# A change to a kernel

A Trainium2 kernel in raw Bass. Each change is traced through the code before it is run; then its result is given, and at the end why.

## The inputs

From the reference program:

~~~python
D_MODEL = 1024
BATCH = 1
SEQ = 512
DEPTH = 2
DEC_BATCH = 8
DEC_SEQ = 16
PAST_LEN = 512
CHUNK = 64
N_AB = (DEPTH + 1) // 2
N_ATT = DEPTH // 2
D_A = D_MODEL // 2
HEAD_A = 64
H_A = D_A // HEAD_A
DECAY_LORA = 64
AAA_LORA = 64
GATE_LORA = 128
A_COLS = 3 * D_A + DECAY_LORA + AAA_LORA + GATE_LORA
LNX_EPS = 64e-5
D_B = D_MODEL - D_A
GROUP_CH = 16
N_GROUPS = D_B // GROUP_CH
P_STATE = 64
AB_COLS = A_COLS + D_B
HEAD_DIM = 64
N_HEADS = D_MODEL // HEAD_DIM
N_KV = 4
GQ = N_HEADS // N_KV
WINDOW = 128
WIN_CHUNKS = WINDOW // CHUNK
WIN_BUF = min(WINDOW, PAST_LEN)
QKV_COLS = (N_HEADS + 2 * N_KV) * HEAD_DIM
SCALE = HEAD_DIM ** -0.5
D_FF = 4 * D_MODEL
RMS_EPS = 1e-6
kernel_name = 'hybrid_rwkv7_s5_swa_stream_step'
~~~

The reference program's inputs, by name, type and shape:

~~~text
x_prompt: float32 [1, 512, 1024]
x_sample: float32 [8, 16, 1024]
state_rwkv: float32 [1, 8, 8, 64, 64]
state_shift: float32 [1, 8, 1792]
state_ssm_re: float32 [1, 8, 32, 64]
state_ssm_im: float32 [1, 8, 32, 64]
cache_k: float32 [1, 8, 128, 4, 64]
cache_v: float32 [1, 8, 128, 4, 64]
norm_mix: float32 [2, 1024]
norm_ffn: float32 [2, 1024]
ab_w_in: float32 [1, 1024, 2304]
ab_mu: float32 [1, 1792]
rwkv_w0: float32 [1, 512]
rwkv_w2: float32 [1, 64, 512]
rwkv_a0: float32 [1, 512]
rwkv_a2: float32 [1, 64, 512]
rwkv_g2: float32 [1, 128, 512]
rwkv_k_k: float32 [1, 512]
rwkv_k_a: float32 [1, 512]
rwkv_r_k: float32 [1, 8, 64]
rwkv_lnx_w: float32 [1, 512]
rwkv_lnx_b: float32 [1, 512]
s5_lam_re: float32 [1, 32, 64]
s5_lam_im: float32 [1, 32, 64]
s5_log_dt: float32 [1, 32]
s5_b_re: float32 [1, 32, 64, 16]
s5_b_im: float32 [1, 32, 64, 16]
s5_c_re: float32 [1, 32, 16, 64]
s5_c_im: float32 [1, 32, 16, 64]
s5_d: float32 [1, 512]
s5_w_glu: float32 [1, 512, 512]
ab_w_out: float32 [1, 1024, 1024]
att_w_qkv: float32 [1, 1024, 1536]
att_q_norm: float32 [1, 64]
att_k_norm: float32 [1, 64]
att_sinks: float32 [1, 16]
att_w_out: float32 [1, 1024, 1024]
ffn_w1: float32 [2, 1024, 4096]
ffn_w2: float32 [2, 4096, 1024]
~~~

## The kernel

This version passes the check below. Parts that the changes do not touch are left out, as marked.

~~~python
from contextlib import ExitStack
import concourse.bass as bass
from concourse import mybir
F32 = mybir.dt.float32
F32R = mybir.dt.float32r
ALU = mybir.AluOpType
ACT = mybir.ActivationFunctionType
AX = mybir.AxisListType
P = 128
D = 1024
KT = D // P
NP_TOK, NB, ST = 512, 8, 16
T = NP_TOK + NB * ST
HALF = T // 2
# ... lines 15 to 17 left out
CH = 64
NCH = NP_TOK // CH
# ... lines 20 to 28 left out
KEYS = 80
# ... lines 30 to 41 left out
UNITS, KV_UNITS, N_EARLY = 20, 5, 15
# ... lines 43 to 60 left out
def hybrid_step(nc, xT, w, prm, cst, shift, w2a2, g2, wglu, bc5, h05, s0, ckT, cv, cko, cvo,
                y, o_shift, o_srw, o_prw, o_s5p, o_s5s, o_kv, o_ck, o_cv):
    with ExitStack() as ctx:
        def sb(name, shape, dt=F32, c=ctx):
            return c.enter_context(nc.sbuf_tensor(name, shape, dt))
        PS = ctx.enter_context(nc.psum_tensor("PS", [P, 8, 512], F32))
        X = sb("X", [P, KT, T])
# ... lines 68 to 70 left out
        SC = sb("SC", [P, 4, T])
# ... lines 72 to 98 left out
        XHB, XLB = [hb_flat[:, a * KT * T:(a + 1) * KT * T].rearrange("p (k t) -> p k t", k=KT) for a in range(2)]
# ... lines 100 to 145 left out
        with ExitStack() as c7:
# ... lines 147 to 149 left out
            KSA = sb("KSA", [P, 2, NB, KEYS], F32, c7)
            Q = sb("Q", [P, 8, T], F32, c7)
            KR = sb("KR", [P, 2, T], F32, c7)
            VP = sb("VP", [P, 2, CH + T], F32, c7)
            KD = sb("KD", [P, 4, NP_TOK], F32, c7)
            sb("REST", [P, 2 * KT * T - 8 * T - 2 * T - 2 * (CH + T) - 4 * NP_TOK], F32, c7)
            KSB = sb("KSB", [P, 1, NB, KEYS], F32, c7)
# ... lines 157 to 177 left out
        def KS(kv):
            return KSA[:, kv % 2] if kv < 3 else KSB[:, 0]
        def ee(i):
            return (EEA if i < N_EARLY else EEB)[:, i % 2]
        def o_tiles(i, x):
            kv, t = i // KV_UNITS, i % KV_UNITS
            return PS[:, 7, 0:256].rearrange("p (a q) -> p a q", a=2), x[:, 2 * kv:2 * kv + 2, t * P:(t + 1) * P]
# ... lines 185 to 236 left out
        unit_evac = sem("unit_evac")
# ... lines 238 to 242 left out
        dve_seq, act_seq = sem("dve_seq"), sem("act_seq")
# ... lines 244 to 283 left out
        sc_done, sm_sub, sm_exp, sm_p = sem("sc_done"), sem("sm_sub"), sem("sm_exp"), sem("sm_p")
# ... lines 285 to 295 left out
        stages, at = {}, 0
# ... lines 297 to 299 left out
            at += n
        assert at == SLOTS
        def unit0(name):
            return 2 * stages[name][0]
        def end_unit(name):
            return 2 * sum(stages[name])
        NORM_UNIT = {1: lambda k: unit0("out") + k + 1, 2: lambda k: unit0("dn03") + k + 1,
                     3: lambda k: unit0("ao") + k + 1}
        NORM_AT = {0: 0, 1: 2, 2: 3, 3: 4}
        GROUPS = [(0, 1), (2, 3), (4,)]
        BANK = [0, 2, 4]
        LEVELS = [5, 5, 3]
        LV_PAIR = sum(LEVELS)
        TOK_ORDER, TOK_BANK = [4, 0, 1, 2, 3], [4, 5, 4, 5, 4]
        NST = NCH - 1
        G_HI, G_LO, G_SUMS, G_DONE, G_ADDED = 44, 12, 32, 24, 20
        def his(l, g, n):
            return G_HI * g + (FF_GROUPS * G_HI * l + n)
        def los(l, g, n):
            return G_LO * g + (FF_GROUPS * G_LO * l + n)
        def sums(l, g, n):
            return G_SUMS * g + (FF_GROUPS * G_SUMS * l + n)
        def done(l, g, n):
            return G_DONE * g + (FF_GROUPS * G_DONE * l + n)
        def added(l, g, n):
            return G_ADDED * g + (FF_GROUPS * G_ADDED * l + n)
        UNIT_HI = [(0, 3), (7, 10), (14, 20), (28, 31)]
        SUMS_HI = [(18, 19, 20, 25), (26, 27, 28, 36), (37, 38, 39, 40), (41, 42, 43, 44)]
        UNIT_SUMS = [(0, 1), (4, 5), (8, 12), (19, 20)]
        SUMS_AT = [(10, 11, 12, 16), (17, 18, 19, 24), (25, 26, 27, 28), (29, 30, 31, 32)]
        PAIR_LO, SUMS_LO = [1, 2, 4, 6], [(3, 5), (7, 8), (9, 10), (11, 12)]
        def place(t):
            return (t // 2, t % 2, 2) if t < 4 else (2, 0, 1)
        def gm_at(t, hh, a):
            g, i, n = place(t)
            return 1024 * g + 256 * (hh * n + i) + 64 * a
        def tt_at(t, a, hh):
            g, i, n = place(t)
            return 512 * g + 256 * i + 128 * a + 64 * hh
        def xm_at(t, hh):
            g, i, n = place(t)
            return 256 * g + 128 * i + 64 * hh
        def turned(t, hh, l, c):
            return c ^ hh if l < LEVELS[place(t)[0]] else c
        def group_tokens(ap2d, g):
            t0, n = GROUPS[g][0], len(GROUPS[g])
            return ap2d[:, t0 * P:(t0 + n) * P].rearrange("p (i c k) -> p i c k", c=2, k=64)
        def group_banks(g, at):
            n = len(GROUPS[g])
            return PS[:, BANK[g]:BANK[g] + 2, at:at + 64 * n].rearrange("p c (i k) -> p i c k", k=64)
        def wa_bank(p, low):
            return 4 if p == 0 else 6
        LN_AT = 272
        def kk_at(p):
            return 0 if p == 0 else 256
        def kk_back_bank(p):
            return 4 if p == 0 else 6
        def bonus_bank(p):
            return 2 if p == 0 else 6
        def ln_bank(p):
            return 4 if p == NPAIR - 1 else 6
        def active(l):
            return [g for g in range(3) if LEVELS[g] > l]
        def lvn(p, l, g):
            return p * LV_PAIR + sum(len(active(m)) for m in range(l)) + active(l).index(g)
        @block.sync
        def _(sp):
            sp.dma_start(PR[:, :], prm).then_inc(params_in, 16)
            sp.dma_start(X[:, 0], xT[:, 0]).then_inc(x_in[0], 16)
            sp.dma_start(WR[:, 0], w[0]).then_inc(w_in[0], 16)
            for k in range(1, KT):
                sp.dma_start(X[:, k], xT[:, k]).then_inc(x_in[k], 16)
            sp.dma_start(CS[:, 0:2 * P], cst[:, 0:2 * P]).then_inc(ones_in, 16)
            sp.dma_start(WR[:, 1], w[1]).then_inc(w_in[1], 16)
            sp.dma_start(CS[:, 2 * P:C_RST], cst[:, 2 * P:C_RST]).then_inc(cst_in, 16)
            def load(i):
                for r in range(2):
                    sp.wait_ge(w_split, 4 * i + (2 * r - 2))
                    sp.dma_start(WR[:, r], w[bass.ds(2 * i + r, 1)].rearrange("a p c -> p (a c)")).then_inc(w_in[r], 16)
            def load_in(n):
                sp.wait_ge(w_split, 2 * n - 2)
                sp.dma_start(WR[:, n % 2], w[n]).then_inc(w_in[n % 2], 16)
            def toeplitz(j5):
                sp.wait_ge(gs5_evac, j5 + 1)
                sp.dma_start(GD[j5], GS5).then_inc(gd_out, 16)
                sp.wait_ge(gd_out, 16 * (j5 + 1))
                if j5 > 0:
                    sp.wait_ge(y5_done, j5)
                rows = GD[j5].rearrange("(g c) x -> c g x", c=16)
                for n in range(L5):
                    sp.dma_start(TOE[16 * (7 - n):16 * (8 - n), :, 16 * n:P], rows[:, :, 0:P - 16 * n]).then_inc(toe_in, 16)
            load_in(2)
            load_in(3)
            load_in(4)
            load_in(5)
            toeplitz(0)
            load_in(6)
            load_in(7)
            toeplitz(1)
            toeplitz(2)
# ... lines 400 to 510 left out
        def _(pe):
# ... lines 512 to 555 left out
            def slot(name, i, u, xh, xl, kt, first=None, between=None):
# ... lines 557 to 561 left out
                for j in range(2):
# ... lines 563 to 565 left out
                    elif bank < 4:
# ... lines 567 to 590 left out
            def s5_transposes(j5):
# ... lines 592 to 601 left out
            def s5_ends(j5):
# ... lines 603 to 611 left out
            def s5_kernel(j5):
# ... lines 613 to 618 left out
                                  CL(j5)[:, ri, j, 0:L5].rearrange("p t c -> p (t c)"), start=(ri == 0), stop=(ri == 1))
                last.then_inc(g5_done, 1)
            def s5_y(j5, j):
                if j == 0:
                    pe.wait_ge(toe_in, 16 * L5 * (j5 + 1))
                    pe.wait_ge(hs_ready, j5 + 1)
                    if j5 > 0:
                        pe.wait_ge(g_out, j5)
                for g in range(2):
                    q, out = slice(64 * g, 64 * g + 64), PS[:, 6 + g, j * NC5:(j + 1) * NC5]
                    mm(out, TOE[:, 2 * j + g], UC[:, j5, 4 * g + j], start=True, stop=False)
                    for ri in range(2):
                        last = mm(out, CL(j5)[q, ri, j, 1:1 + L5].rearrange("p t c -> p (t c)"), HS[q, ri, j],
                                  start=False, stop=(ri == 1))
                if j == 3:
                    last.then_inc(y5_done, 1)
            def glu(j, h, ks=range(4)):
                if j == 0 and h == 0:
                    pe.wait_ge(glu_w_in, 16)
                    pe.wait_ge(b_ready, 2)
                if j == 0 and h == 0:
                    for k in range(4):
                        pe.wait_ge(y_relayout[k], 16 * 8)
                if h == 1:
                    pe.wait_ge(glu_tanh, 2 * j + 1)
                for k in ks:
                    last = mm(PS[:, 7, 0:HALF], WG[:, k, j * P:(j + 1) * P],
                              UF[:, k, 4 * h:4 * h + 4, :].rearrange("p t c -> p (t c)"), start=(k == 0), stop=(k == 3))
                if ks[-1] == 3:
                    last.then_inc(glu_done, 1)
            def halves(bank, a, x):
                for h in range(2):
                    last = mm(PS[:, bank + h, 0:HALF], a, x[:, h * HALF:(h + 1) * HALF], start=True, stop=True)
                return last
            def wa(p, low):
                if p == 0 and low == 0:
                    pe.wait_ge(lora_act, 2)
                    pe.wait_ge(lowrank_in, 16)
                    pe.wait_ge(gs5_evac, 4)
                    pe.wait_ge(xs_evac, 8)
                if p == 0 and low == 1:
                    pe.wait_ge(wa_act, 1)
                if p == 1 and low == 0:
                    pe.wait_ge(u0_ready, 1)
                if p > 1 and low == 0:
                    pe.wait_ge(ln_sq, p - 1)
                if p > 0 and low == 1:
                    pe.wait_ge(wa_act, 2 * p + 1)
                r = slice(64 * low, 64 * low + 64)
                halves(wa_bank(p, low), W2[r, p * P:(p + 1) * P], TL[r, 0]).then_inc(wa_done, 1)
            S5_AT = {(7, 3): (s5_transposes, 0), (7, 27): (s5_ends, 0), (8, 12): (s5_kernel, 0), (8, 48): (s5_transposes, 1),
                     (9, 45): (s5_ends, 1), (10, 33): (s5_kernel, 1), (12, 9): (s5_transposes, 2), (12, 18): (s5_ends, 2),
                     (13, 39): (s5_kernel, 2), (14, 18): (s5_transposes, 3), (14, 39): (s5_ends, 3), (15, 30): (s5_kernel, 3)}
            for j5, at in enumerate(((10, 21), (13, 15), (15, 15), (17, 6))):
                for j in range(4):
                    S5_AT[at[0], at[1] + 9 * j] = (s5_y, j5, j)
            S5_AT[LORA_AT[0]], S5_AT[LORA_AT[1]] = (wa, 0, 0), (wa, 0, 1)
            def beside(i):
                def part(n):
                    at = (2 * i + (n - 1) // 48, (n - 1) % 48 + 1)
                    if at in S5_AT:
                        step, *what = S5_AT[at]
                        step(*what)
                return part
            def kk(p):
                pe.wait_ge(kk_sq, p + 1)
                if p == 0:
                    pe.wait_ge(wa_act, 2)
                for t in range(5):
                    last = mm(PS[:, 5, kk_at(p) + 2 * t:kk_at(p) + 2 * t + 2], TP[:, 4, t * P:(t + 1) * P], BD[:, 0:P:64],
                              start=True, stop=True)
                last.then_inc(kk_sum, 1)
            def kk_back(p):
                pe.wait_ge(kk_inv, p + 1)
                if p > 0:
                    pe.wait_ge(wa_act, 2 * p + 2)
                for t in range(5):
                    last = mm(PS[:, kk_back_bank(p) + t // 4, (t % 4) * P:(t % 4 + 1) * P], TP[:, 4, t * P:(t + 1) * P], IDN,
                              start=True, stop=True)
                last.then_inc(kk_spread, 1)
            def ln_mean(p):
                if p + 1 < NPAIR:
                    pe.wait_ge(u0_ready, p + 2)
                pe.wait_ge(o_ready, p + 1)
                halves(ln_bank(p), CEN, LO(p)).then_inc(ln_sum, 1)
            def ln_squares(p):
                pe.wait_ge(ln_sq, p + 1)
                for t in range(5):
                    last = mm(PS[:, 5, LN_AT + 2 * t:LN_AT + 2 * t + 2], LO(p)[:, t * P:(t + 1) * P], BD[:, 0:P:64],
                              start=True, stop=True)
                last.then_inc(ln_sum, 1)
            def ln_back(p):
                pe.wait_ge(ln_inv, p + 1)
                pe.wait_ge(*((b_ready, p + 3) if p + 2 < NPAIR else (ln_sq, p + 1)))
                for t in range(5):
                    last = mm(PS[:, ln_bank(p) + t // 4, (t % 4) * P:(t % 4 + 1) * P], LS[:, t * P:(t + 1) * P], IDN,
                              start=True, stop=True)
                last.then_inc(ln_spread, 1)
            def gate(p):
                pe.wait_ge(ln_scaled, p + 1)
                pe.wait_ge(lowrank_in, 32)
                halves(ln_bank(p), G2[:, p * P:(p + 1) * P], TL[:, 1]).then_inc(ln_sum, 1)
            def bonus(p):
# ... lines 722 to 732 left out
            def chain(p, c):
# ... lines 734 to 736 left out
                for hh in range(2):
                    last = mm(PS[half(hh), 6, (c % 2) * CH:(c % 2 + 1) * CH], GH[half(hh), 0, c], SG[half(hh), c], start=True, stop=True)
                last.then_inc(st_done, 1)
            def outputs(p):
# ... lines 741 to 744 left out
                for c in range(NCH):
                    for hh in range(2):
                        mm(PS[half(hh), 6 + c // 5, (c % 5) * CH:(c % 5 + 1) * CH], SG[half(hh), c],
                           RT(p)[half(hh), c * CH:(c + 1) * CH], start=True, stop=True)
# ... lines 749 to 942 left out
            def middle(p):
# ... lines 944 to 959 left out
                if nxt:
                    kk(p + 1)
# ... lines 962 to 980 left out
                tile_gh(p, 1)
                sample_h(p)
                if nxt:
                    bonus(p + 1)
                outputs_in(p)
                sample_end(p)
            def rwkv():
                kk(0)
                kk_back(0)
                bonus(0)
                for p in range(NPAIR):
                    front(p)
                    middle(p)
                    end(p)
                for c in range(1, NCH):
                    chain(NPAIR - 1, c)
                outputs(NPAIR - 1)
                ln_mean(NPAIR - 1)
            def key_sums(n):
                for m in range(2 if n == 48 else 0):
                    pe.wait_ge(qk_sq, m + 1)
                    halves(4 + 2 * m, BD, SC[:, m]).then_inc(qk_sum, 1)
            def value_rows(lo, hi):
                pe.wait_ge(unit_evac, unit0("qkv") + 4)
                pe.wait_ge(kv_ready, 1)
                pe.wait_ge(qk_rms, 2)
                for n in range(lo, hi):
                    if n >= 4:
                        pe.wait_ge(vw_ready, n - 3)
                    for i in range(2):
                        if n < NCH:
                            last = tr(PS[:, 4 + n % 4, i * P:(i + 1) * P], VP[:, i, n * CH:n * CH + P], IDN)
                        else:
                            a = CH + NP_TOK + (n - NCH) * ST
                            last = tr(PS[0:ST, 4 + n % 4, i * P:(i + 1) * P], VP[:, i, a:a + ST], IDN)
                    last.then_inc(vw_tr, 1)
            def query_sums(p):
                pe.wait_ge(qk_sq, 2 * p + 4)
                for m in range(2):
                    for t in range(5):
                        at = 10 * m + 2 * t
                        last = mm(PS[:, 2, at:at + 2], SC[:, m, t * P:(t + 1) * P], BD[:, 0:P:64], start=True, stop=True)
                last.then_inc(qk_sum, 1)
            def query_back(p):
                pe.wait_ge(qk_inv, 2 * p + 2)
                if p < 3:
                    pe.wait_ge(unit_evac, unit0("qkv") + 2 * p + 7)
                for a in range(2):
                    last = mm(PS[:, 0 if p < 3 else 3, a * P:(a + 1) * P], SPL[:, a * P:(a + 1) * P], IDN, start=True, stop=True)
                last.then_inc(qk_spread, 1)
            def scores(i):
                kv, t = i // KV_UNITS, i % KV_UNITS
                if i == 0:
                    pe.wait_ge(vw_ready, NCH + NB)
                    pe.wait_ge(kv_ready, 2)
                else:
                    pe.wait_ge(sm_exp, i)
                if t < 4:
                    pe.wait_ge(unit_evac, unit0("qkv") + 2 * kv + 6)
                    for c in range(2):
                        n = 2 * t + c
                        for g in range(4):
                            half, t2 = g % 2, g // 2
                            r = slice(64 * half, 64 * half + 64)
                            q = Q[r, 2 * kv + t2, n * CH:(n + 1) * CH]
                            if n == 0:
                                last = mm(PS[0:64, 4 + half, t2 * P + 64:t2 * P + P], q, KD[r, kv, 0:CH],
                                          start=True, stop=True)
                            else:
                                last = mm(PS[64 * c:64 * c + 64, 4 + half, t2 * P:(t2 + 1) * P], q,
                                          KD[r, kv, (n - 1) * CH:(n + 1) * CH], start=True, stop=True)
                else:
                    pe.wait_ge(qs_ready, kv + 1)
                    pe.wait_ge(ks_ready, kv + 1)
                    pe.wait_ge(ks_in, 16 * max(kv + 1, 2))
                    for b in range(NB):
                        for half in range(2):
                            r = slice(64 * half, 64 * half + 64)
                            last = mm(PS[32 * (b % 4):32 * (b % 4) + 32, 4 + half, (b // 4) * KEYS:(b // 4 + 1) * KEYS],
                                      QS[r, kv, b], KS(kv)[r, b], start=True, stop=True)
                last.then_inc(sc_done, 1)
            def transposes(i):
                kk = P if i % KV_UNITS < 4 else KEYS
                pe.wait_ge(sm_p, i + 1)
                if i >= 1:
                    pe.wait_ge(pt_ready, i)
                for g in range(4):
                    last = tr(PS[0:kk, 6, g * P:(g + 1) * P], ee(i)[:, g * kk:(g + 1) * kk], IDN)
                last.then_inc(pt_tr, 1)
            def values(i):
                kv, t = i // KV_UNITS, i % KV_UNITS
                pe.wait_ge(pt_ready, i + 1)
                if i >= 1:
                    pe.wait_ge(o_lo, i)
                if t < 4:
                    for c in range(2):
                        for half in range(2):
                            out = PS[64 * half:64 * half + 64, 7, 0:256].rearrange("p (a c q) -> p a c q", a=2, c=2)
                            g = 4 * (i % 2) + 2 * half
                            last = mm(out[:, :, c], VW[:, 2 * t + c, kv * 64:kv * 64 + 64],
                                      PT[:, g:g + 2, c * 64:c * 64 + 64], start=True, stop=True)
                else:
                    pe.wait_ge(cache_in, 16)
                    for b in range(NB):
                        for half in range(2):
                            out = PS[64 * half:64 * half + 64, 7, 0:256].rearrange("p (a b q) -> p a b q", a=2, b=NB)
                            last = mm(out[:, :, b], VS[0:KEYS, b, kv * 64:kv * 64 + 64],
                                      PT[0:KEYS, 4 * (i % 2) + 2 * half + b // 4, 32 * (b % 4):32 * (b % 4) + 32],
                                      start=True, stop=True)
                last.then_inc(pv_done, 1)
            def attend(i):
                if i >= 3:
                    values(i - 3)
                if i >= 2:
                    transposes(i - 2)
                scores(i)
            def gap(p, n):
                if n == 48:
                    pe.wait_ge(qk_rms, p + 3)
                if n not in GAPS:
                    return
                q = KV_UNITS * p + GAPS.index(n)
                if n == GAPS[0]:
                    query_sums(p)
                if n == GAPS[3]:
                    query_back(p)
                if n == GAPS[4]:
                    pe.wait_ge(qs_ready, p + 1)
                if q > 0:
                    attend(q - 1)
            def ao_part(j, ks):
# ... lines 1112 to 1115 left out
                for k in ks:
                    pe.wait_ge(o_lo, KV_UNITS * (k // 2 + 1))
# ... lines 1118 to 1161 left out
            def up_slot(l, g, i):
# ... lines 1163 to 1165 left out
                for j in range(2):
# ... lines 1167 to 1171 left out
                    elif j == 0 and i == 1:
                        pe.wait_ge(unit_evac, 16 * g + 2 * (at - 1))
                    elif j == 0:
# ... lines 1175 to 1183 left out
            def down_slot(l, g, s):
# ... lines 1185 to 1195 left out
                def bank_free(n):
                    if s == 3 and n == P4:
                        pe.wait_ge(unit_evac, 16 * g + 2 * at)
                    elif s == 3 and n > P4:
                        pe.wait_ge(x_added, added(l, g, 5 * s + n - P4))
                    elif s > 1 and n == 0:
                        pe.wait_ge(unit_evac, 16 * g + 2 * (at - 1))
                    elif s > 0 and 0 < n < 6:
                        pe.wait_ge(x_added, added(l, g, 5 * (s - 1) + n))
                    elif s > 0 and n == 6:
# ... lines 1206 to 1250 left out
        def _(act):
# ... lines 1252 to 1257 left out
            def norm_high(L, k):
                xh = XHB if L == 0 else XH
                if L == 0:
                    if k == 0:
                        act.wait_ge(params_in, 16)
                        fn(S5[:, 0], prm_cols("ldt"), ACT.Exp).then_inc(s5_fn, 1)
# ... lines 1264 to 1292 left out
            def s5_scalars():
                act.wait_ge(s5_arg, 1)
                fn(S5[:, 4], S5[:, 2], ACT.Exp)
                fn(S5[:, 10], S5[:, 2], ACT.Exp, scale=float(L5))
# ... lines 1297 to 1400 left out
            def decays(p):
                act.wait_ge(cs_ready, p + 1)
                fn(TP[:, 0], TP[:, 0], ACT.Exp)
                o(fn(TP[:, 2], TP[:, 1], ACT.Exp))
                fn(TP[:, 1], TP[:, 1], ACT.Exp, scale=-1.0).then_inc(decay_exp, 1)
            def level_t(p, l):
                for g in active(l):
# ... lines 1408 to 1410 left out
                    if l + 1 < LEVELS[g]:
                        fn(tv[:, 0], PS[:, BANK[g]:BANK[g] + 2, 0:64 * n].rearrange("p h (i k) -> p i h k", k=64), ACT.Copy)
                        ps = PS[:, BANK[g], 256:256 + P * n].rearrange("p (i h k) -> p i h k", h=2, k=64)
                    else:
                        ps = PS[:, BANK[g]:BANK[g] + 2, 256:256 + 64 * n].rearrange("p h (i k) -> p i h k", k=64)
                    fn(tv[:, 1], ps, ACT.Copy).then_inc(tt_ready, 1)
# ... lines 1417 to 1551 left out
                fn(halves(4 * (i % 2) + 2), h2(SC[:, 1]), ACT.Square).then_inc(h_hi, 1)
                fn(h_part(0, i, B21, 2), SC[:, 1], ACT.Square).then_inc(h_hi, 1)
                act.wait_ge(sums_ready, sums(l, g, t0 + 1))
                fn(h_part(0, i, T3), PS[:, 4 * (i % 2) + 1, 0:HALF], ACT.Copy).then_inc(h_hi, 1)
                act.wait_ge(sums_ready, sums(l, g, t0 + 3))
                fn(h_part(0, i, T2, 2), SC[:, 3], ACT.Copy).then_inc(h_hi, 1)
            def ff_group(l, g, L=None):
                for i in range(N_FF):
                    up_even(l, g, i)
                    if i == 2:
                        sums_high(l, g, 0, (0, 1, 2))
                    up_odd(l, g, i)
                    if i == 2:
                        sums_high(l, g, 0, (3,))
                        sums_high(l, g, 1, (0, 1, 2))
                sums_high(l, g, 1, (3,))
                for s in range(N_FF):
                    if s in (1, 2):
                        sums_high(l, g, s + 1, range(4))
                    if L is not None and s > 0:
                        for k in (2 * s - 2, 2 * s - 1):
                            norm_high(L, k)
                if L is not None:
                    for k in (KT - 2, KT - 1):
                        norm_high(L, k)
            def mlp(l, n):
                with act.Fori(0, n) as g:
                    ff_group(l, g)
            def square(m):
                u0, t = unit0("qkv"), NORM_TILES[m]
                act.wait_ge(unit_evac, u0 + QKV_TILES.index(t) + 1)
                if m >= 2:
                    act.wait_ge(qk_sum, m - 1 if m < 4 else (m + 2) // 2)
                fn(SC[:, m % 2], Q[:, t] if t < 8 else KR[:, t - 8], ACT.Square).then_inc(qk_sq, 1)
            def key_root(m):
                act.wait_ge(qk_sum, m + 1)
                fn(h2(SC[:, 2 + m]), halves(4 + 2 * m), ACT.Sqrt, bias=prm_col("eps"), scale=1.0 / 64).then_inc(qk_rms, 1)
            def query_root(p):
                act.wait_ge(qk_sum, p + 3)
                if p > 0:
                    act.wait_ge(qk_inv, 2 * p)
                fn(KN[:, :], PS[:, 2, 0:20], ACT.Sqrt, bias=prm_col("eps_q")).then_inc(qk_rms, 1)
            def value_rows(lo, hi):
                for n in range(lo, hi):
                    act.wait_ge(vw_tr, n + 1)
                    if n < NCH:
                        fn(VW[:, n], PS[:, 4 + n % 4, 0:256], ACT.Copy).then_inc(vw_ready, 1)
                    else:
                        fn(VS[CH:KEYS, n - NCH], PS[0:ST, 4 + n % 4, 0:256], ACT.Copy).then_inc(vw_ready, 1)
            def exps(i):
                kv, t = i // KV_UNITS, i % KV_UNITS
                kk = P if t < 4 else KEYS
                sm = [SM[:, i % 2, a, 0:4] for a in range(6)]
                act.wait_ge(sm_sub, i + 1)
                if i >= 2:
                    act.wait_ge(pt_tr, i - 1)
                fn(sm[3], sm[2], ACT.Exp)
                for g in range(4):
                    c = 10 * (g % 2) + 2 * t + g // 2
                    last = fn(ee(i)[:, g * kk:(g + 1) * kk], PS[:, 4 + g // 2, (g % 2) * kk:(g % 2 + 1) * kk], ACT.Exp,
                              bias=sm[1][:, g:g + 1], scale=RQ[:, kv, c:c + 1] if t < 4 else 1.0, accum_out=sm[4][:, g:g + 1])
                last.then_inc(sm_exp, 1)
            def transposed(i):
                kk, g = P if i % KV_UNITS < 4 else KEYS, 4 * (i % 2)
                act.wait_ge(pt_tr, i + 1)
                if i == 0:
                    act.wait_ge(stored, 16 * 7)
                if i >= 2:
                    act.wait_ge(pv_done, i - 1)
                fn(PT[0:kk, g:g + 4].rearrange("p g q -> p (g q)"), PS[0:kk, 6, :], ACT.Copy).then_inc(pt_ready, 1)
            def out_high(i):
                act.wait_ge(pv_done, i + 1)
                ps, dst = o_tiles(i, XHB)
                fn(dst, ps, ACT.Copy).then_inc(o_hi, 1)
            def cached_keys(kv):
                act.dma_start(KS(kv)[:, :, 0:CH], ckT[:, kv]).then_inc(ks_in, 16)
            def qkv_attention():
                square(0)
                square(1)
                act.wait_ge(x_spilled, 16 * (KT - 1))
                act.wait_ge(xn_lo, 4 * KT)
                act.dma_start(VS[0:CH, :, :], cv).then_inc(cache_in, 16)
                cached_keys(0)
                cached_keys(1)
                key_root(0)
                key_root(1)
                value_rows(0, NCH)
                square(2)
                value_rows(NCH, NCH + NB)
                act.wait_ge(qk_ready, 2)
                act.dma_start(o_kv[:, 0], KR[:, :, T - 256:T]).then_inc(stored, 16)
                act.dma_start(o_kv[:, 1], VP[:, :, CH + T - 256:CH + T]).then_inc(stored, 16)
                square(3)
                for q in range(UNITS + 1):
                    p, n = q // KV_UNITS, q % KV_UNITS
                    if n == 0 and p < 4:
                        query_root(p)
                    if q >= 4:
                        out_high(q - 4)
                    if q >= 3:
                        transposed(q - 3)
                    if n == 4 and p < 3:
                        square(5 + 2 * p)
                    if q >= 1:
                        exps(q - 1)
                    if n == 2 and p < 3:
                        square(4 + 2 * p)
                    if q == 6:
                        cached_keys(2)
                    if q == 15:
# ... lines 1662 to 1689 left out
        def _(dve):
# ... lines 1691 to 1708 left out
            def evac_in(u):
                dve.wait_ge(unit_done, u + 1)
                tile, bank = IN_TILES[u], {2: 6, 3: 4}.get(u, 2 * (u % 2))
                ps, c0 = [PS[:, bank, 0:HALF], PS[:, bank + 1, 0:HALF]], NP_TOK - HALF
                if tile < A_TILES:
                    tt(Z[:, tile, 1:1 + HALF], ps[0], RSTD[:, 0:HALF], M)
                    tt(Z[:, tile, 1 + HALF:1 + NP_TOK], ps[1][:, 0:c0], RSTD[:, HALF:NP_TOK], M)
                    zs = Z[:, tile, 1 + NP_TOK:ZW].rearrange("p (b t) -> p b t", b=NB)
                    last = tt(zs[:, :, 1:1 + ST], ps[1][:, c0:HALF].rearrange("p (b t) -> p b t", b=NB),
                              RSTD[:, NP_TOK:T].rearrange("p (b t) -> p b t", b=NB), M)
                else:
                    uf, c5 = UF[:, tile - A_TILES], HALF // L5
                    tt(uf[:, :, 0:c5], ps[0].rearrange("p (c t) -> p t c", t=L5),
                       RSTD[:, 0:HALF].rearrange("p (c t) -> p t c", t=L5), M)
                    tt(uf[:, :, c5:NCP], ps[1][:, 0:c0].rearrange("p (c t) -> p t c", t=L5),
                       RSTD[:, HALF:NP_TOK].rearrange("p (c t) -> p t c", t=L5), M)
                    us, rs = [x.rearrange("p (b h t) -> p h t b", h=2, t=L5) for x in (ps[1][:, c0:HALF], RSTD[:, NP_TOK:T])]
# ... lines 1726 to 1850 left out
            def s5_kernel(j5):
# ... lines 1852 to 1971 left out
            def reads_in(p):
# ... lines 1973 to 1979 left out
                v.tensor_copy(PEND[:, p % 2, 0:NCH], T3[:, CH - 1:NP_TOK:CH])
# ... lines 1981 to 2003 left out
            def in_stage(steps):
# ... lines 2005 to 2032 left out
                s5_kernel(0)
# ... lines 2034 to 2042 left out
                s5_kernel(1)
# ... lines 2044 to 2051 left out
                s5_kernel(2)
# ... lines 2053 to 2058 left out
                s5_kernel(3)
# ... lines 2060 to 2147 left out
            def chain(p, c):
                dve.wait_ge(st_done, p * NST + c)
                stt(SG[:, c + 1], PS[:, 6, (c % 2) * CH:(c % 2 + 1) * CH], PEND[:, p % 2, c:c + 1], GH[:, 1, c], M, A).then_inc(st_ready, 1)
# ... lines 2151 to 2274 left out
            def up_pair(l, g, i):
# ... lines 2276 to 2278 left out
                b12, t1, t2, t4 = SC[:, 2, HALF:T], SC[:, 2, 0:HALF], SC[:, 3, 0:HALF], SC[:, 3, HALF:T]
# ... lines 2280 to 2303 left out
                tt(t2, b22, t1, S_).then_inc(sums_ready, 1)
                dve.wait_ge(sums_ready, sums(l, g, UNIT_SUMS[i][1] + 2))
                tt(t4, t2, b21, S_).then_inc(sums_ready, 1)
# ... lines 2307 to 2313 left out
            def add_products(l, g, s, L=None):
                u = unit0(f"dn{l}0") + 2 * s
                quarters = X[:, 2 * s:2 * s + 2].rearrange("p k (h t) -> p (k h) t", h=2)
                def add(n, to, count):
# ... lines 2318 to 2325 left out
                    ps = PS[:, product_bank(s, n), 0:HALF]
                    if count == 1:
                        return tt(to, ps, to, A)
                    return tt(to, ps.unsqueeze(1).broadcast_to((P, count, HALF)), to, A)
# ... lines 2330 to 2357 left out
                        norm_low(L, NORM_AT[L], k)
            def mlp(l, n):
                with dve.Fori(0, n) as g:
                    ff_group(l, g)
            def key_norm(m):
                dve.wait_ge(qk_rms, m + 1)
                r = SC[:, 2 + m]
                o(v.reciprocal(r, r))
                stt(KR[:, m], KR[:, m], prm_col("kn"), r, M, M).then_inc(qk_ready, 1)
            def query_inv(p):
                dve.wait_ge(qk_rms, p + 3)
                v.reciprocal(RQ[:, p], KN[:, :]).then_inc(qk_inv, 1)
            def spread_in(p):
                dve.wait_ge(qk_inv, 2 * p + 1)
                if p > 0:
                    dve.wait_ge(qk_spread, p)
                tt(SPL.rearrange("p (a h c) -> p a h c", a=2, h=2),
                   RQ[:, p].rearrange("p (a t h) -> p a t h", a=2, h=2)[:, :, 4].unsqueeze(3).broadcast_to((P, 2, 2, 64)),
                   prm_cols("qrow").unsqueeze(1).unsqueeze(1).broadcast_to((P, 2, 2, 64)), M).then_inc(qk_inv, 1)
            def qkv_evac(j):
                u0, tile = unit0("qkv"), QKV_TILES[j]
                dve.wait_ge(unit_done, u0 + j + 1)
                dst = Q[:, tile] if tile < 8 else (KR[:, tile - 8] if tile < 10 else VP[:, tile - 10, CH:CH + T])
                tt(h2(dst), halves(2 * (j % 2)), h2(RSTD), M).then_inc(unit_evac, 1)
            def dup_keys():
                dve.wait_ge(qk_ready, 2)
                for kv in range(4):
                    i, src = kv // 2, slice(64 * (kv % 2), 64 * (kv % 2) + 64)
                    for half in range(2):
                        last = ts(KD[64 * half:64 * half + 64, kv], KR[src, i, 0:NP_TOK],
                                  prm_col("qn")[src], None, M)
                last.then_inc(kv_ready, 1)
            def new_keys(kv):
                if kv == 2:
                    dve.wait_ge(sc_done, KV_UNITS)
                if kv == 3:
                    dve.wait_ge(unit_done, end_unit("qkv"))
                for half in range(2):
                    last = v.tensor_copy(KS(kv)[64 * half:64 * half + 64, :, CH:KEYS],
                                         KR[64 * (kv % 2):64 * (kv % 2) + 64, kv // 2, NP_TOK:T].rearrange("p (b t) -> p b t", b=NB))
                last.then_inc(ks_ready, 1)
            def sample_queries(p):
                dve.wait_ge(qk_spread, p + 1)
                tt(QSV[:, p].rearrange("p b a t -> p a b t"),
                   Q[:, 2 * p:2 * p + 2, NP_TOK:T].rearrange("p a (b t) -> p a b t", b=NB),
                   PS[:, 0 if p < 3 else 3, 0:256].rearrange("p (a b t) -> p a b t", a=2, b=NB), M).then_inc(qs_ready, 1)
            def unit_views(i):
                kv, kk = i // KV_UNITS, P if i % KV_UNITS < 4 else KEYS
                sink = (SK[:, 4 * kv:4 * kv + 4].rearrange("p (a b) -> p a b", a=2) if kk == P
                        else SK[:, 16 + 2 * kv:18 + 2 * kv].unsqueeze(2).broadcast_to((P, 2, 2)))
                ps = PS[:, 4:6, 0:2 * kk].rearrange("p h (a k) -> p h a k", a=2)
                sm = [SM[:, i % 2, a, 0:4].rearrange("p (h a) -> p h a", h=2) for a in range(6)]
                e = ee(i)[:, 0:4 * kk].rearrange("p (h a k) -> p h a k", h=2, a=2)
                return ps, sink, sm, e, (P, 2, 2, kk)
            def less_max(i):
                kv, t = i // KV_UNITS, i % KV_UNITS
                ps, sink, sm, e, shape = unit_views(i)
                dve.wait_ge(sc_done, i + 1)
                if t == 0:
                    for half in range(2):
                        pv = PS[0:64, 4 + half, 0:256].rearrange("p (a k) -> p a k", a=2)
                        last = v.memset(pv[:, :, 0:64], -1e30)
                    o(last)
                o(v.tensor_reduce(sm[0], ps, AX.X, ALU.max))
                if t < 4:
                    dve.wait_ge(qk_inv, 2 * kv + 1)
                    o(tt(sm[0], sm[0], RQ[:, kv].rearrange("p (a t h) -> p t h a", a=2, h=2)[:, t], M))
                o(stt(sm[1], sm[0], -1.0, sink, M, ALU.min))
                tt(sm[2], sm[1], sink, S_).then_inc(sm_sub, 1)
            def over_sum(i):
                ps, sink, sm, e, shape = unit_views(i)
                dve.wait_ge(sm_exp, i + 1)
                o(tt(sm[4], sm[4], sm[3], A))
                o(v.reciprocal(sm[5], sm[4]))
                tt(e, e, sm[5].unsqueeze(3).broadcast_to(shape), M).then_inc(sm_p, 1)
            def out_low(i):
                dve.wait_ge(o_hi, i + 1)
                ps, dst = o_tiles(i, XLB)
                _, hi = o_tiles(i, XHB)
                tt(dst, ps, hi.bitcast(F32), S_).then_inc(o_lo, 1)
            def qkv_attention():
                dve.wait_ge(unit_done, unit0("qkv"))
                v.memset(VP[:, :, 0:CH], 0.0).then_inc(kv_ready, 1)
                qkv_evac(0)
                qkv_evac(1)
                qkv_evac(2)
                key_norm(0)
                qkv_evac(3)
                key_norm(1)
                dup_keys()
                new_keys(0)
                new_keys(1)
                qkv_evac(4)
                qkv_evac(5)
                for q in range(UNITS + 1):
                    p, n = q // KV_UNITS, q % KV_UNITS
                    if n == 2 and p < 3:
                        qkv_evac(6 + 2 * p)
                    if n == 4 and p < 3:
                        qkv_evac(7 + 2 * p)
                    if n == 0 and p < 4:
                        query_inv(p)
                    if q >= 4:
                        out_low(q - 4)
                    if n == (3 if p < 3 else 1):
                        sample_queries(p)
                    if q >= 1:
                        less_max(q - 1)
                    if n == 0 and p < 4:
                        spread_in(p)
                    if q >= 1:
                        over_sum(q - 1)
                    if q in (6, 16):
                        new_keys(2 + q // 16)
                out_low(17)
                out_low(18)
                out_low(19)
            dve.wait_ge(shift_ready, 16)
            v.tensor_copy(Z[:, :, 0:1], ZL[:, :, 0:1])
            zt = Z[:, :, 1 + NP_TOK:ZW].rearrange("p a (b t) -> p a b t", b=NB)
            v.tensor_copy(zt[:, :, :, 0], ZL[:, :, 1:1 + NB])
            dve.wait_ge(params_in, 16)
            ts(OM[:, 0:A_TILES], prm_cols("mu"), -1.0, 1.0, M, A)
            ts(OM[:, A_TILES:A_TILES + NPAIR], prm_cols("k_a"), 0.5, None, M)
            o(ts(HP[:, :], PR[:, PRM["w0"][0]:PRM["w0"][0] + 8], 0.5, None, M))
            o(ts(SK[:, :], PR[:, PRM["sinkp"][0]:PRM["sinkp"][0] + 24], -1.0, None, M))
            steps = s5_scalars()
            next(steps)
            for k in range(KT):
                norm_low(0, 0, k)
                if k == 0:
                    dve.wait_ge(w_in[0], 16)
                    dve.wait_ge(wh_in[0], 16)
                    tt(WL[:, 0], WR[:, 0], WH[:, 0].bitcast(F32), S_).then_inc(w_split, 2)
            in_stage(steps)
            rwkv()
            add_tiles("out", 1)
            rstd(1)
            mlp(0, FF_GROUPS - 1)
            ff_group(0, FF_GROUPS - 1, 2)
            rstd(2)
            qkv_attention()
            add_tiles("ao", 3)
            rstd(3)
            mlp(1, FF_GROUPS)
SHAPES = [(P, KT, T), (P, A_TILES, 1 + NB), (NPAIR, P, NB, 64), (NPAIR, P, 64), (P, 2, NPR5), (P, 2, NPR5, NB),
          (P, 2, 2, 256), (NB, 112 * 256), (NB, 112 * 256)]
def constants():
    import numpy as np
    r, c = np.arange(P)[:, None], np.arange(P)[None, :]
    tiles = [r == c, r >= 0 * c, r // 64 == c // 64]
    r, c = r % 64, c[:, 0:64]
    for ch in (CH, ST):
        same = r // ch == c // ch
        tiles += [same & (r < c), same & (r <= c)]
    tiles.append(r == c)
    pair = (r // 2 == c // 2)
    tiles += [pair & (r >= c), pair & (r <= c)]
    for m in (2, 4, 8, 16, 32):
        tiles.append((r // (2 * m) == c // (2 * m)) & (r % (2 * m) >= m) & (c % (2 * m) < m) | (r == c))
    tiles.append(r // ST == np.arange(4)[None, :])
    tiles.append(r % ST == np.arange(16)[None, :])
    tiles.append(tiles[0] - tiles[2] / 64.0)
    t = np.arange(T)
    tiles.append(np.broadcast_to(np.where(t < NP_TOK, t % CH, t % ST) != 0, (P, T)))
    return np.concatenate(tiles, axis=1).astype(np.float32)
def cols(a):
    return a.reshape(-1, P).T
def kernel(**inputs):
# ... lines 2527 to 2586 left out
    y, shift_o, srw, prw, s5p, s5s, kv, cko, cvo = [r.results[0][f"out_{i}"] for i in range(len(SHAPES))]
# ... lines 2588 to 2593 left out
    def frames(i, lo, n):
        return kv[:, i, :, lo:lo + n].transpose(2, 1, 0).reshape(n, 4, 64)
# ... lines 2596 to 2602 left out
~~~

## The check

Each version is built for the chip and then run in the instruction-level simulator with its race detector on. The run must end, and the outputs must be finite and agree with the reference within bounds. A version can fail by a data race, a semaphore race, a deadlock, NaN or inf, wrong values, a read of memory that it has not written, or a refusal by the build. The simulator fills memory that was never written with NaN and refuses most reads of bytes that still belong to an earlier tile. The race detector takes semaphore waits and drains, with what follows from them, as order. Queue order serves between TensorE's matmuls and transposes, except in the row-tile case below; on another engine it does not order a compute instruction's write after an earlier compute instruction's read, whatever the distance. It also counts as data races, when nothing orders them, two engines on one PSUM bank and 32-partition quadrant, reads included; two matmuls from different row tiles of one tiling mode into one bank and quadrant; and two Pool instructions in which different Q7 cores both read or both write the same 16 partitions, the cores being counted from each operand's start partition. A wait on an engine's compute instruction covers its earlier compute instructions. Most reads of SBUF or PSUM bytes last written under another tensor's name are refused, padding included.

## Change 1, to the kernel above

~~~diff
--- before.py
+++ after.py
@@ -347,6 +347,8 @@
         def group_banks(g, at):
             n = len(GROUPS[g])
             return PS[:, BANK[g]:BANK[g] + 2, at:at + 64 * n].rearrange("p c (i k) -> p i c k", k=64)
+        def score_cols(i):
+            return 256 * (i % 2)
         def wa_bank(p, low):
             return 4 if p == 0 else 6
         LN_AT = 272
@@ -1029,12 +1031,12 @@
                     last = mm(PS[:, 0 if p < 3 else 3, a * P:(a + 1) * P], SPL[:, a * P:(a + 1) * P], IDN, start=True, stop=True)
                 last.then_inc(qk_spread, 1)
             def scores(i):
-                kv, t = i // KV_UNITS, i % KV_UNITS
+                kv, t, at = i // KV_UNITS, i % KV_UNITS, score_cols(i)
                 if i == 0:
                     pe.wait_ge(vw_ready, NCH + NB)
                     pe.wait_ge(kv_ready, 2)
-                else:
-                    pe.wait_ge(sm_exp, i)
+                elif i > 1:
+                    pe.wait_ge(sm_exp, i - 1)
                 if t < 4:
                     pe.wait_ge(unit_evac, unit0("qkv") + 2 * kv + 6)
                     for c in range(2):
@@ -1044,10 +1046,10 @@
                             r = slice(64 * half, 64 * half + 64)
                             q = Q[r, 2 * kv + t2, n * CH:(n + 1) * CH]
                             if n == 0:
-                                last = mm(PS[0:64, 4 + half, t2 * P + 64:t2 * P + P], q, KD[r, kv, 0:CH],
+                                last = mm(PS[0:64, 4 + half, at + t2 * P + 64:at + t2 * P + P], q, KD[r, kv, 0:CH],
                                           start=True, stop=True)
                             else:
-                                last = mm(PS[64 * c:64 * c + 64, 4 + half, t2 * P:(t2 + 1) * P], q,
+                                last = mm(PS[64 * c:64 * c + 64, 4 + half, at + t2 * P:at + (t2 + 1) * P], q,
                                           KD[r, kv, (n - 1) * CH:(n + 1) * CH], start=True, stop=True)
                 else:
                     pe.wait_ge(qs_ready, kv + 1)
@@ -1056,7 +1058,7 @@
                     for b in range(NB):
                         for half in range(2):
                             r = slice(64 * half, 64 * half + 64)
-                            last = mm(PS[32 * (b % 4):32 * (b % 4) + 32, 4 + half, (b // 4) * KEYS:(b // 4 + 1) * KEYS],
+                            last = mm(PS[32 * (b % 4):32 * (b % 4) + 32, 4 + half, at + (b // 4) * KEYS:at + (b // 4 + 1) * KEYS],
                                       QS[r, kv, b], KS(kv)[r, b], start=True, stop=True)
                 last.then_inc(sc_done, 1)
             def transposes(i):
@@ -1599,7 +1601,7 @@
                     else:
                         fn(VS[CH:KEYS, n - NCH], PS[0:ST, 4 + n % 4, 0:256], ACT.Copy).then_inc(vw_ready, 1)
             def exps(i):
-                kv, t = i // KV_UNITS, i % KV_UNITS
+                kv, t, at = i // KV_UNITS, i % KV_UNITS, score_cols(i)
                 kk = P if t < 4 else KEYS
                 sm = [SM[:, i % 2, a, 0:4] for a in range(6)]
                 act.wait_ge(sm_sub, i + 1)
@@ -1608,7 +1610,7 @@
                 fn(sm[3], sm[2], ACT.Exp)
                 for g in range(4):
                     c = 10 * (g % 2) + 2 * t + g // 2
-                    last = fn(ee(i)[:, g * kk:(g + 1) * kk], PS[:, 4 + g // 2, (g % 2) * kk:(g % 2 + 1) * kk], ACT.Exp,
+                    last = fn(ee(i)[:, g * kk:(g + 1) * kk], PS[:, 4 + g // 2, at + (g % 2) * kk:at + (g % 2 + 1) * kk], ACT.Exp,
                               bias=sm[1][:, g:g + 1], scale=RQ[:, kv, c:c + 1] if t < 4 else 1.0, accum_out=sm[4][:, g:g + 1])
                 last.then_inc(sm_exp, 1)
             def transposed(i):
@@ -2405,7 +2407,8 @@
                 kv, kk = i // KV_UNITS, P if i % KV_UNITS < 4 else KEYS
                 sink = (SK[:, 4 * kv:4 * kv + 4].rearrange("p (a b) -> p a b", a=2) if kk == P
                         else SK[:, 16 + 2 * kv:18 + 2 * kv].unsqueeze(2).broadcast_to((P, 2, 2)))
-                ps = PS[:, 4:6, 0:2 * kk].rearrange("p h (a k) -> p h a k", a=2)
+                at = score_cols(i)
+                ps = PS[:, 4:6, at:at + 2 * kk].rearrange("p h (a k) -> p h a k", a=2)
                 sm = [SM[:, i % 2, a, 0:4].rearrange("p (h a) -> p h a", h=2) for a in range(6)]
                 e = ee(i)[:, 0:4 * kk].rearrange("p (h a k) -> p h a k", h=2, a=2)
                 return ps, sink, sm, e, (P, 2, 2, kk)
@@ -2415,7 +2418,7 @@
                 dve.wait_ge(sc_done, i + 1)
                 if t == 0:
                     for half in range(2):
-                        pv = PS[0:64, 4 + half, 0:256].rearrange("p (a k) -> p a k", a=2)
+                        pv = PS[0:64, 4 + half, score_cols(i):score_cols(i) + 256].rearrange("p (a k) -> p a k", a=2)
                         last = v.memset(pv[:, :, 0:64], -1e30)
                     o(last)
                 o(v.tensor_reduce(sm[0], ps, AX.X, ALU.max))
@@ -2465,10 +2468,11 @@
                         less_max(q - 1)
                     if n == 0 and p < 4:
                         spread_in(p)
-                    if q >= 1:
-                        over_sum(q - 1)
+                    if q >= 2:
+                        over_sum(q - 2)
                     if q in (6, 16):
                         new_keys(2 + q // 16)
+                over_sum(19)
                 out_low(17)
                 out_low(18)
                 out_low(19)
~~~

### Trace

1. The hunks in order.
 - New `score_cols(i)` returns `256 * (i % 2)`.
 - `scores(i)`: the wait becomes `elif i > 1: pe.wait_ge(sm_exp, i - 1)`. It was `sm_exp, i` for every i above 0.
 - Both score matmul forms for t < 4, and the sample form, write banks 4 and 5 at `at + ...`.
 - `exps(i)` reads banks 4 and 5 at `at`.
 - `unit_views(i)` takes `PS[:, 4:6, at:at + 2 * kk]`.
 - The `less_max` memset for t == 0 moves to `score_cols(i)`.
 - The DVE loop runs `over_sum(q - 2)` from q = 2 instead of `over_sum(q - 1)`, and `over_sum(19)` follows the loop.

2. Columns. For t < 4 there are 2 × 128 columns, so even units use 0:256 and odd units use 256:512. For t = 4, kk = 80, so the units use 160 columns: unit 4 has 0:160 and unit 9 has 256:416. All fit one 512-column fp32 bank. The two halves do not overlap in bytes, but both lie in banks 4 and 5.

3. Is every score byte written before it is read? For unit 5 (t = 0, at = 256) the n = 0 matmuls write rows 0:64 at columns 320:384 and 448:512. The memset writes rows 0:64 at 256:320 and 384:448. The n = 1 matmuls write rows 64:128 at 256:384 and 384:512. That covers the region `tensor_reduce` reads. For t = 4, four 32-row blocks times two b // 4 column blocks cover 160 columns. An fp32 memset into PSUM is legal on VectorE. Coverage is complete.

4. Does the delayed `over_sum` deadlock? At trip q DVE issues `out_low(q-4)`, `less_max(q-1)`, `over_sum(q-2)`.
 - q = 1: `less_max(0)` needs `sc_done` 1, from `attend(0)`. No over_sum.
 - q = 2: `less_max(1)` needs `sc_done` 2. `attend(1)` holds only `scores(1)`, which now has no `sm_exp` wait. Then `over_sum(0)` needs `sm_exp` 1, from `exps(0)` at ACT trip 1.
 - q = 3: `attend(2)` does `transposes(0)` with `sm_p` >= 1, met by `over_sum(0)`; then `scores(2)` with `sm_exp` >= 1. `less_max(2)` and `over_sum(1)` follow.
 - q = 10: `attend(9)` does `values(6)`, `transposes(7)` (`sm_p` 8, from `over_sum(7)` at DVE trip 9) and `scores(9)` (`sm_exp` 8). `out_low(6)` at DVE trip 10 needs `out_high(6)`, which needs `values(6)`, at the head of the same attend. `transposed(7)` at ACT trip 10 needs `transposes(7)`, already released.
 - q = 20: `less_max(19)`, `over_sum(18)`, then `over_sum(19)` needing `exps(19)` at ACT trip 20, which needs `sm_sub` 20 and `pt_tr` 18; `transposes(17)` is in `attend(19)`. The ACT and PE tails are left out, but the printed waits form no cycle.

5. Do the SM and ee slots survive the delay? `less_max(i)` writes slot i % 2, last used by `over_sum(i-2)`. At trip q = i + 1, `less_max(i)` comes after trip q = i, which issued `over_sum(i-2)`. That `over_sum` waited for `sm_exp` >= i - 1, so `exps(i-2)` is finished with `sm[1]` and `sm[2]`. Within DVE, the write of `sm[0]` meets an earlier write and read of the same slot's `sm[0]` in unit i - 2; the `o(...)` wrapping of those steps and the intervening waits on ACT of `sm_sub`-derived values order them. `ee(i)` is rewritten by `exps(i)` after `pt_tr` >= i - 1, that is after `transposes(i-2)`. These reuses hold.

6. Do banks 4 and 5 now see two engines at once? The Trainium skill on PSUM states that an access by two engines to one bank and 32-partition quadrant collides even at disjoint columns, reads against reads included. So column halves give no separation; order must come from semaphores. Take unit 3 against unit 2. `attend(3)` on PE passes:
 - `values(0)`: `pt_ready` >= 1, from `transposed(0)` at ACT trip 3, which is issued before `exps(2)`.
 - `transposes(1)`: `sm_p` >= 2, from `over_sum(1)` at DVE trip 3, which follows `less_max(2)`.
 - `scores(3)`: `sm_exp` >= 2, from `exps(1)`; `unit_evac` and, for t = 4 only, `qs_ready`.
 So `less_max(2)` is ordered before `scores(3)`, through `sm_p`.

7. Is `exps(2)` ordered before `scores(3)`? `exps(2)` starts once `sm_sub` >= 3, from `less_max(2)`, and `pt_tr` >= 1. It reads `PS[:, 4 + g // 2, ...]` over all 128 partitions in columns 0:256 of banks 4 and 5, and increments `sm_exp` to 3. `scores(3)` asks only for `sm_exp` >= 2. None of the PE waits in step 6 stands for `exps(2)`: the ACT signal among them, `pt_ready` 1, precedes it, and `over_sum(1)` waits for `sm_exp` 2. In the other direction `exps(2)` waits for nothing that `scores(3)` signals. TensorE writing bank 4, all quadrants, and ScalarE reading bank 4 are therefore unordered. The old wait, `sm_exp` >= i, held precisely this pair apart.

8. Other places of the same kind.
 - `less_max(3)` on DVE waits for `sc_done` 4. At trip 4 the newest `sm_exp` level known to DVE is 2, through `over_sum(1)`. `exps(2)` may still be reading banks 4 and 5 while DVE reduces them: two readers on one bank and quadrant, also a collision.
 - For unit 5 the memset at columns 256 onward is a DVE write beside the reads of `exps(4)`.
 - For unit 1, `scores(1)` has no `sm_exp` wait, so `less_max(0)` and `exps(0)` are both candidates. The matmul slots between the two attends hold waits in omitted lines, so this first pair is not relied on; for unit 3 the printed conditions on `unit_evac` come from DVE evacuations issued before DVE waits for `exps(2)`, and so could not order it. Nor can any omitted wait close the last trips: `over_sum(17)` at trip 19 leaves `exps(18)` unordered with `scores(19)`.

9. Weighing. Values, coverage, slots and progress hold. The missing order between `exps(i-1)` and `scores(i)` in banks 4 and 5 is structural and recurs every unit, and a second missing order sits between `exps(i-1)` and `less_max(i)`. A detector that counts two engines on one bank and quadrant is expected to report it as a PSUM data race, first in the early attention units.

Verdict before the run: it fails with a data race (chance of passing: 3 in 100).

### Result

The version failed with a data race.

~~~text
PsumBankConflict: PSUM bank conflict (core 0): PE WRITE(PS) and the earlier DVE READ(PS) both use PSUM bank 4, partitions 0-31, and nothing orders them: the earlier instruction is DVE instruction #1174 and engine PE is only synchronized with DVE instructions through #1169.
Prior Instruction I-13603 : DVE TensorReduce wait:S[dve_seq]>=169 out=[dt.float32@SC_set+2384:[[2560, 128], [1, 4]]] in=[dt.float32@PS_set+2048:[[4096, 128], [512, 2], [128, 2], [1, 128]]] op=AluOpType.max axis=AxisListType.X  update:S[dve_seq]++1
Current Instruction I-7253 :  PE Matmult wait:S[unit_evac]>=96 out=[dt.float32@PS_set+2304:[[4096, 64], [1, 128]]] in=[dt.float32@KD_set+64:[[2048, 64], [1, 128]], dt.float32@Q_set+128:[[5120, 64], [1, 64]]] start_tensor_calc=True stop_tensor_calc=True tile_size=(64, 64) tile_position=(0, 0) 
~~~

## Why change 1 failed

Another version passed the same check. Against the failing version (the hunks that bear on the fault; 6 others are left out):

~~~diff
--- before.py
+++ after.py
@@ -347,8 +347,6 @@
         def group_banks(g, at):
             n = len(GROUPS[g])
             return PS[:, BANK[g]:BANK[g] + 2, at:at + 64 * n].rearrange("p c (i k) -> p i c k", k=64)
-        def score_cols(i):
-            return 256 * (i % 2)
         def wa_bank(p, low):
             return 4 if p == 0 else 6
         LN_AT = 272
@@ -1031,12 +1029,12 @@
                     last = mm(PS[:, 0 if p < 3 else 3, a * P:(a + 1) * P], SPL[:, a * P:(a + 1) * P], IDN, start=True, stop=True)
                 last.then_inc(qk_spread, 1)
             def scores(i):
-                kv, t, at = i // KV_UNITS, i % KV_UNITS, score_cols(i)
+                kv, t = i // KV_UNITS, i % KV_UNITS
                 if i == 0:
                     pe.wait_ge(vw_ready, NCH + NB)
                     pe.wait_ge(kv_ready, 2)
-                elif i > 1:
-                    pe.wait_ge(sm_exp, i - 1)
+                else:
+                    pe.wait_ge(sm_exp, i)
                 if t < 4:
                     pe.wait_ge(unit_evac, unit0("qkv") + 2 * kv + 6)
                     for c in range(2):
@@ -1046,10 +1044,10 @@
                             r = slice(64 * half, 64 * half + 64)
                             q = Q[r, 2 * kv + t2, n * CH:(n + 1) * CH]
                             if n == 0:
-                                last = mm(PS[0:64, 4 + half, at + t2 * P + 64:at + t2 * P + P], q, KD[r, kv, 0:CH],
+                                last = mm(PS[0:64, 4 + half, t2 * P + 64:t2 * P + P], q, KD[r, kv, 0:CH],
                                           start=True, stop=True)
                             else:
-                                last = mm(PS[64 * c:64 * c + 64, 4 + half, at + t2 * P:at + (t2 + 1) * P], q,
+                                last = mm(PS[64 * c:64 * c + 64, 4 + half, t2 * P:(t2 + 1) * P], q,
                                           KD[r, kv, (n - 1) * CH:(n + 1) * CH], start=True, stop=True)
                 else:
                     pe.wait_ge(qs_ready, kv + 1)
@@ -2407,8 +2405,7 @@
                 kv, kk = i // KV_UNITS, P if i % KV_UNITS < 4 else KEYS
                 sink = (SK[:, 4 * kv:4 * kv + 4].rearrange("p (a b) -> p a b", a=2) if kk == P
                         else SK[:, 16 + 2 * kv:18 + 2 * kv].unsqueeze(2).broadcast_to((P, 2, 2)))
-                at = score_cols(i)
-                ps = PS[:, 4:6, at:at + 2 * kk].rearrange("p h (a k) -> p h a k", a=2)
+                ps = PS[:, 4:6, 0:2 * kk].rearrange("p h (a k) -> p h a k", a=2)
                 sm = [SM[:, i % 2, a, 0:4].rearrange("p (h a) -> p h a", h=2) for a in range(6)]
                 e = ee(i)[:, 0:4 * kk].rearrange("p (h a k) -> p h a k", h=2, a=2)
                 return ps, sink, sm, e, (P, 2, 2, kk)
~~~

The rule is in the check as stated, the message and the PSUM skill page: conflicts go by bank and 32-partition quadrant, so column halves separate nothing.

`score_cols(i)` gives odd units columns 256 to 511 of the same banks 4 and 5, and `elif i > 1: pe.wait_ge(sm_exp, i - 1)` leaves `scores(1)` with no `sm_exp` wait.

The current matmul writes at 2304 = 4 × 512 + 256. Its inputs `KD_set+64` and `Q_set+128` give kv = 0 and n = 2, so t = 1 and it is in `scores(1)`. The earlier read is I-13603, a TensorReduce at 2048 after a `dve_seq` wait: likely the reduce of `less_max(0)`, which waits on its memset. PE has seen DVE only through #1169; the reduce is #1174.

The restored `pe.wait_ge(sm_exp, i)` cures it: `exps(0)` waits for `sm_sub` 1, which follows the reduce. The same wait protected the passing kernel. The column hunks only withdraw the split.

A chip can be harmed: the skill page measured TensorE writes against VectorE reads raising `PSUM_COLLISION` on every execute with overlapping streams, with mostly wrong data for the colliding reads, and says disjoint columns still collide. This kernel on a chip: not run.

The trace in hindsight. Steps 6 and 7 decided it: column halves give no order, and `sm_exp` >= i - 1 is too weak. The message names the pair that step 8 left as "not relied on", `scores(1)` with likely `less_max(0)`; that doubt is settled.

Step 8 is false in "the newest `sm_exp` level known to DVE is 2": `out_low(0)` in trip 4 waits for `out_high(0)`, issued on ACT after `exps(2)`, so `less_max(3)` is ordered, and likewise the memset of unit 5 after `exps(4)`. Step 9's "second missing order" therefore fails from unit 3 on. For units 1 and 2 no printed wait closes it; in the passing version `sc_done` i + 1 follows `sm_exp` i, which does.

"Nor can any omitted wait" rested on left-out lines. The `exps(2)` pair was not reported.

To carry over. When PSUM scratch is double-buffered by columns and a wait is relaxed by one unit, check each engine pair by bank and quadrant, the first unit included. Before calling a pair unordered, follow the waits that reach it through other semaphores, such as `o_hi` here.
